# A change to a kernel

A Trainium2 kernel in raw Bass. Each change is traced through the code before it is run; then its result is given, and at the end why.

## The inputs

From the reference program:

~~~python
D_MODEL = 1024
BATCH = 1
SEQ = 256
DEPTH = 1
CTX_LEN = 256
GRID_W = 64
A_HEADS = 4
A_DK = 128
A_DV = 128
A_KW = A_HEADS * A_DK
A_VW = A_HEADS * A_DV
A_CHUNK = 64
B_GROUPS = 4
B_GW = 128
B_W = B_GROUPS * B_GW
B_CHUNK = 2 * GRID_W
D_FF = -(-8 * D_MODEL // (3 * 256)) * 256
N_MOD = 6
EPS = 1e-6
CTX_STATE_COLS = 2 * A_KW + A_VW
SPLIT_IDX = (A_KW, 2 * A_KW, 2 * A_KW + A_VW, 3 * A_KW + A_VW, 3 * A_KW + 2 * A_VW,
             3 * A_KW + 2 * A_VW + B_W, 3 * A_KW + 2 * A_VW + 2 * B_W,
             3 * A_KW + 2 * A_VW + 2 * B_W + D_MODEL)
IN_COLS = 3 * A_KW + 2 * A_VW + 2 * B_W + 2 * D_MODEL
DEPTH_2 = 2
N_MIXERS = 2
N_SB_LAYERS = (DEPTH_2 + 1) // 2
N_MLA_LAYERS = DEPTH_2 // 2
Q_BLOCK = 128
SB_HEADS = 16
SB_HEAD_DIM = D_MODEL // SB_HEADS
MLA_HEADS = 16
MLA_Q_LORA = 256
MLA_KV_LORA = 128
MLA_NOPE_DIM = 64
MLA_ROPE_DIM = 32
MLA_V_DIM = 64
ROPE_THETA = 10000.0
D_FF_2 = 2816
FFN_RESIDUAL_WEIGHT = 0.5
N_NORMS_PER_LAYER = 6
def setup_inputs(seed=0):
    out = dict(first_inputs(seed))
    for name, value in second_inputs(seed + 1).items():
        if name != "x":
            out[name + "_2"] = value
    return out
def setup_inputs(seed=0):
    import zlib
    import numpy as np
    out = dict(_drawn_inputs(seed))
    spreads = {}
    factors = {'ctx': 4.762,
     'c_ctx': 6.229,
     'b_mod': 3.159,
     'g_norm_a': 2.827,
     'ln_v_g': 5.714,
     'ln_v_b': 36.357,
     'b_s': 3.184,
     'mla_q_norm_2': 3.235}
    for name, (base, spread) in spreads.items():
        noise = np.random.default_rng([zlib.crc32(name.encode()), seed]).standard_normal(out[name].shape)
        drawn = base * np.exp(spread * noise) if base else spread * noise
        out[name] = __import__('jax').numpy.asarray(drawn.astype(out[name].dtype))
    for name, factor in factors.items():
        out[name] = (out[name] * factor).astype(out[name].dtype)
    return out
~~~

## The kernel

This version passes the check below. Parts that the changes do not touch are left out, as marked.

~~~python
from contextlib import ExitStack
import concourse.bass as bass
from concourse import mybir
F32 = mybir.dt.float32
F32R = mybir.dt.float32r
I32 = mybir.dt.int32
ALU = mybir.AluOpType
ACT = mybir.ActivationFunctionType
AX = mybir.AxisListType.X
P = 128
T = 256
D = 1024
KD = D // P
# ... lines 14 to 23 left out
C_ID, C_ONE, C_TRI, C_NEG, C_INV, C_SGN, C_SEL, C_END = 0, 128, 256, 384, 512, 513, 514, 516
S_CC, S_BMOD, S_GMIX, S_GFFN, S_GFIN, S_GNA, S_LBG, S_NG2, S_QN, S_KVN, S_END = (
# ... lines 26 to 53 left out
    def sig(self, kind, *of):
        n = self.count[kind] = self.count.get(kind, 0) + 1
        assert self.value.setdefault((kind, *of), n) == n, (kind, of)
        return (self.sems.get(kind), 1)
    def at(self, kind, *of):
        return (self.sems[kind], self.value[kind, *of]) if self.known else (None, 0)
# ... lines 60 to 63 left out
class Ring:
# ... lines 65 to 69 left out
    def take(self, name, free):
        n = len(self.tiles)
        while self.i % n in self.held:
            self.i += 1
        z, self.i = self.i % n, self.i + 1
        before = self.free.get(z)
        self.place[name], self.free[z] = z, free
        return self.tiles[z], before
    def hold(self, name):
        self.held.add(self.place[name])
    def release(self, name):
        self.held.remove(self.place[name])
    def of(self, name):
        return self.tiles[self.place.get(name, 0)]
# ... lines 84 to 92 left out
    def wait_ge(self, sem, value):
        if sem is not None and self.met.get(sem.num, 0) < value:
            self.met[sem.num] = value
            self.eng.wait_ge(sem, value)
def build(nc, a, out):
    plan = weight_plan()
    chunk = {(kind, i): j for j, (kind, i, _) in enumerate(plan)}
    ctx = ExitStack()
    with ctx:
# ... lines 102 to 108 left out
        def sem(name):
            return ctx.enter_context(nc.semaphore(name))
        CST = fixed("CST", C_END)
        SM = fixed("SM", S_END)
        silc_at = (base[0] + 31) // 32 * 32
        SILC = fixed("SILC", 256, shape=[P, 8, 32])
        MOD = fixed("MOD", 96, shape=[P, 48, 2])
        VEC = fixed("VEC", 64)
# ... lines 117 to 120 left out
        X = fixed("X", 2048, shape=[P, 2, 1024])
        XF = at_("XF", [P, KD, T], x_at)
        GROW = [fixed(f"GROW{i}", 1024) for i in range(2)]
# ... lines 124 to 133 left out
        RB = tmp("RB", 0, T, 2)
        SQ = tmp("SQ", 2, T, 7)
        TA = tmp("TA", 7, T, 2)
        SS = at_("SS", [P, 12, P], tmp_at)
        SL = tmp("SL", 0, T, 2)
        GG = tmp("GG", 2, T, 2)
        Y = tmp("Y", 4, 512, 2)
# ... lines 141 to 144 left out
        BANK = Ring([ctx.enter_context(nc.psum_tensor(f"PS{i}", [P, 512], F32)) for i in range(8)])
        IDN = CST[:, C_ID:C_ID + 128]
        ONE = CST[:, C_ONE:C_ONE + 128]
        TRI = CST[:, C_TRI:C_TRI + 128]
        NEGM = CST[:, C_NEG:C_NEG + 128]
        EPSV = VEC[:, 60:61]
# ... lines 151 to 157 stand in the diff
        ROW = ph("ROW", 72, [P, 3, 512])
        WST = ph("WST", 78, [P, 4, P])
        HH = ph("HH", 0, [P, KD, T], F32R)
        HL = ph("HL", 8, [P, KD, T], F32R)
        HCH = ph("HCH", 16, [P, KD, T], F32R)
        HCL = ph("HCL", 24, [P, KD, T], F32R)
# ... lines 164 to 190 left out
        AV = VEC[:, 24:40]
        HV = VEC[:, 44:60]
# ... lines 193 to 203 left out
        XN = Ring([ph(f"XN{i}", 64 + 4 * i, [P, 1024]) for i in range(2)])
        TN = Ring([ph(f"TN{i}", 72 + 2 * i, [P, 512]) for i in range(2)])
# ... lines 206 to 211 left out
        QK = Ring([ph(f"QK{i}", 40 + 2 * i, [P, 2, T]) for i in range(2)])
        AB = Ring([ph(f"AB{i}", 60 + 1.5 * i, [P, 384]) for i in range(4)])
        LNB = Ring([ph(f"LNB{i}", 66 + 1.5 * i, [P, 384]) for i in range(4)])
        SPB = Ring([ph(f"SPB{i}", 72 + 1.5 * i, [P, 384]) for i in range(4)])
        AW = Ring([ph(f"AW{i}", 78 + 1.5 * i, [P, 384]) for i in range(4)])
        NU = at_("NU", [P, 2, P], PB + 57 * KB)
        RK = ph("RK", 58, [P, T])
# ... lines 219 to 231 left out
        PX = Ring([ph(f"PX{i}", 8 + 2 * i, [P, 512]) for i in range(4)])
# ... lines 233 to 237 left out
        PT = Ring([ph(f"PT{i}", 88 + 2 * i, [P, 512]) for i in range(3)])
        MX = Ring([ph(f"MX{i}", 94 + i / 32, [P, 4]) for i in range(6)])
        RD = Ring([ph(f"RD{i}", 94.25 + i / 32, [P, 4]) for i in range(4)])
# ... lines 241 to 250 left out
        def two(t):
            return t.rearrange("p (a b) -> p a b", a=2)
# ... lines 253 to 264 left out
        sig, at = V.sig, V.at
# ... lines 266 to 268 left out
        s_mod = {i: sem(f"s_mod{i}") for i in FIRST}
        s_const, s_ctx, s_xf, s_out = sem("s_const"), sem("s_ctx"), sem("s_xf"), sem("s_out")
        s_row, s_pos, s_x = sem("s_row"), sem("s_pos"), sem("s_xrow")
        s_grow = [sem(f"s_grow{i}") for i in range(2)]
# ... lines 273 to 278 left out
        def after(name):
            return at(*name) if name else (None, 0)
        def bank(name, free):
            tile, before = BANK.take(name, free)
            return tile, after(before)
# ... lines 284 to 289 left out
        def pe_program(pe, e):
# ... lines 291 to 307 left out
            def by_k_step(k, group, xh, xl, ready):
                pe.wait_ge(*ready)
                for kind, i, name, free in group:
                    w, wl, split = weights(kind, 2 * i + k // 4)
                    pe.wait_ge(*split)
                    if k == 0:
                        b, empty = bank(name, free)
                        pe.wait_ge(*empty)
                    b = BANK.of(name)
                    for t in range(2):
                        o_ = b[:, t * T:(t + 1) * T]
                        c = slice(k % 4 * 256 + t * P, k % 4 * 256 + t * P + P)
# ... lines 320 to 325 left out
            def token_chunk(kind, i, name, free, xh, xl, ready):
                b, empty = bank(name, free)
                pe.wait_ge(*ready)
                pe.wait_ge(*empty)
                for t in range(2):
                    for k in range(KD):
                        w, wl, split = weights(kind, 2 * i + k // 4)
                        pe.wait_ge(*split)
                        c = slice(k % 4 * 256, k % 4 * 256 + 256)
# ... lines 335 to 338 left out
            def turned_rows(out_, cols, c0, n):
                for z in range(n):
                    m = e.matmul(out_[:, z * P:(z + 1) * P], cols[:, c0 + z:c0 + z + 1].to_broadcast([P, P]), IDN,
                                 start=True, stop=True)
                return m
            def sums(nm, k0, k1):
                if k0 == 0:
                    b, empty = bank(("st", nm), ("rs", nm))
                    pe.wait_ge(*empty)
                b = BANK.of(("st", nm))
                for k in range(k0, k1):
                    pe.wait_ge(*at("sq", nm, k))
# ... lines 351 to 361 stand in the diff
                        m = e.matmul(b[:, 0:T], CST[:, C_SEL:C_SEL + 1].to_broadcast([P, P]), mr[:, :],
                                     start=True, stop=True)
                    else:
                        for t in range(2):
                            m = e.matmul(b[:, 2 * t:2 * t + 2], mr[:, t * P:(t + 1) * P],
# ... lines 367 to 373 stand in the diff
                    p0 = k % 4 * 32
                    m = e.matmul(b[p0:p0 + 32, 0:T], SILC[:, k, :], w[:, k * T:(k + 1) * T], start=(k < 4),
                                 stop=(k >= 4), skip_group_check=True)
                m.then_inc(*sig("modp", i))
                mods_finish()
                rows.append(i)
            def mod_first(i):
                mod_chunk(i, MC[i], (s_mod[i], 16))
            def mods(*chunks):
                for i in chunks:
                    j = chunk["mod", i]
                    mod_chunk(i, RAW2[slot[j]], (s_raw[slot[j]], 16 * (j // SLOTS + 1)))
                    used[j] = ("modp", i)
            pe.wait_ge(*CONST)
            pe.wait_ge(*at("act", "silc"))
            def gate_group(src, c0, n):
# ... lines 390 to 414 stand in the diff
                    step(k)
            for c in range(2):
                token_chunk("win", 4 + c, ("vt", 0, c), ("vc", 0, c), HH, HL, at("hl", 3))
                token_chunk("win", 4 + c, ("vt", 1, c), ("vc", 1, c), HCH, HCL, at("hcl", 3))
            for c in range(2):
                pair("win", 6 + c, ("pl", "Q", c), ("plc", "Q", c), HH, HL, at("hl", 3))
            def plain(nm, c, i):
                pair("win", i, ("pl", nm, c), ("plc", nm, c), HH, HL, at("hl", 3))
                mods_finish()
            def vb_chunk(c):
                token_chunk("win", 8 + c, ("vb", c), ("vbc", c), HH, HL, at("hl", 3))
            def gla_scores(dr):
                b, empty = bank(("gs", dr), ("gsc", dr))
# ... lines 428 to 437 left out
                for z in range(2):
                    b, empty = bank(("kt", dr, z), ("ktc", dr, z))
# ... lines 440 to 445 left out
            def gla_states(dr):
                b3 = []
                for z in range(3):
                    b, empty = bank(("gst", dr, z), ("ss", dr, 2, 3))
# ... lines 450 to 452 left out
                pe.wait_ge(*at("vc", 1, 1))
# ... lines 454 to 491 left out
            for dr in range(2):
                b, empty = bank(("s0", dr), ("s0c", dr))
                pe.wait_ge(*at("kcc", 3))
                pe.wait_ge(*at("vc", 1, 1))
# ... lines 496 to 553 left out
            for which, (kind, low) in enumerate((("wpa", "al"), ("wpb", "bl"))):
                xh, xl = AH[:, 4 * which:4 * which + 4, :], AL[:, 4 * which:4 * which + 4, :]
                for c in range(2):
                    for t2 in range(2):
                        name = ("mg", which, c, t2)
                        b, empty = bank(name, ("mgd", "a" if which == 0 else "b", c, t2))
                        pe.wait_ge(*at("dve", low))
# ... lines 561 to 570 left out
            def turn(b, h, z):
                o_, empty = bank(("xt", b, h, z), ("tn", b, h, z))
                src = XN.of(("x", h)) if b == 0 else X[:, h, :]
# ... lines 574 to 628 left out
            def out_step(name, kind, xh, xl, low, free):
                def step(p, h):
                    pe.wait_ge(*low(p, h))
                    m = wide((name,), kind, p, h, lambda n: free(h, n), xh[:, p, h * P:(h + 1) * P],
                             xl[:, p, h * P:(h + 1) * P], p == 0, p == KD - 1)
                    if h or p == KD - 1:
                        m.then_inc(*sig(name, p, h))
                        used[chunk[kind, p]] = (name, p, h)
                return step
            def ffn(v):
                def step(p, h):
                    between = None
                    if p >= 7 and p % 4 == 3 and p <= UP + 3:
                        between = turn_gated(v, p // 4 - 1, h)
                        next(between)
                    if p < UP:
                        j, c = p // 4, p % 4
                        pe.wait_ge(*at("xl", v, h, c // 2))
                        m = narrow(("up", v, j, h), "up", UP * FFN[v] + p, h, ("gg", v, j, h), c == 0, c == 3, between)
                        if h or c == 3:
                            m.then_inc(*sig("up", v, p, h))
                        used[chunk["up", UP * FFN[v] + p]] = ("up", v, p, 1)
                    else:
                        d = p - UP
                        pe.wait_ge(*at("gl", v, d // 2, h))
                        m = wide(("dn", v), "down", FT * FFN[v] + d, h,
                                 lambda n: ("y", v + 1, h, n) if v == 0 else ("x", v + 1, h, 0),
                                 GH[:, d, h * P:(h + 1) * P], GL[:, d, h * P:(h + 1) * P], d == 0, d == FT - 1)
                        if between:
                            next(between)
                        if h or d == FT - 1:
                            m.then_inc(*sig("dn", v, d, h))
                        used[chunk["down", FT * FFN[v] + d]] = ("dn", v, d, 1)
# ... lines 662 to 885 left out
            for i in range(2, 9):
# ... lines 887 to 891 left out
                if i == 2:
                    BANK.hold(("mlao_", 0, 0))
                    BANK.hold(("mlao_", 0, 1))
# ... lines 895 to 900 left out
            BANK.release(("mlao_", 0, 0))
            BANK.release(("mlao_", 0, 1))
# ... lines 903 to 909 left out
        def act_program(ac, e):
            cursor = [0]
            def split(last):
                while cursor[0] <= min(last, len(plan) - 1):
                    j = cursor[0]
                    if plan[j][0] == "mod":
                        cursor[0] += 1
                        continue
                    s, c = slot[j], plan[j][2]
                    ac.wait_ge(s_raw[s], 16 * (j // SLOTS + 1))
                    e.activation(WH[s][:, 0:c], RAW[s][:, 0:c], ACT.Copy).then_inc(*sig("hi", j))
                    cursor[0] += 1
            def split_to(kind, i):
                split(chunk[kind, i if kind == "mod" else 2 * i + 1] + 5)
            def rows_in(n):
                e.dma_start(GROW[n % 2][:, :], a["grow"][n:n + 1, :].to_broadcast([P, D])).then_inc(s_grow[n % 2], 16)
            def squares(nm, src, ready):
                for k in range(KD):
                    q, before = SQ.take(("sq", nm, k), ("st", nm, k))
                    ac.wait_ge(*after(before))
                    ac.wait_ge(*ready)
                    e.activation(q[:, :], src[:, k, :], ACT.Square).then_inc(*sig("sq", nm, k))
            def root(nm):
                rb, before = RB.take(("rb", nm), None)
                ac.wait_ge(*at("st", nm, KD - 1))
                e.activation(rb[:, :], BANK.of(("st", nm))[:, 0:T], ACT.Sqrt, bias=EPSV,
                             scale=1.0 / D).then_inc(*sig("rs", nm))
            def modulated(kind, src, dst, z):
# ... lines 938 to 943 stand in the diff
            c2 = SM[:, S_CC:S_CC + 16].rearrange("p (k c) -> p k c", c=2)
            e.activation(SILC[:, :, 0:2], c2, ACT.Silu).then_inc(*sig("act", "silc"))
            e.preload_act_table_set("exp_and_others")
            ac.wait_ge(*at("dve", "lb", 1))
            e.activation(LBV[:, 8:24], LBV[:, 8:24], ACT.Exp).then_inc(*sig("act", "lb e"))
# ... lines 949 to 961 stand in the diff
            split(5)
            rows_in(0)
            for c0, n in ((0, 2), (2, 1), (3, 1)):
                for src, dst in enumerate((FX, FC)):
                    for c in range(c0, c0 + n):
                        ac.wait_ge(*at("fg", src, c))
                        e.activation(dst[:, 2 * c:2 * c + 2, :], two(BANK.of(("fg", src, c))[:, :]),
                                     ACT.Sigmoid).then_inc(*sig("fs", src, c))
                split_to("win", c0 + n - 1)
            for c in range(2):
                for src, dst in enumerate((VTX, VTC)):
                    ac.wait_ge(*at("vt", src, c))
                    e.activation(dst[:, :, c * 256:(c + 1) * 256], two(BANK.of(("vt", src, c))[:, :]),
                                 ACT.Copy).then_inc(*sig("vc", src, c))
                split_to("win", 4 + c)
            for i in range(3):
                e.dma_start(ROW[:, i, :], a["rows"][i:i + 1, :].to_broadcast([P, 512])).then_inc(s_row, 16)
# ... lines 979 to 985 left out
            def plain(dst, nm, c, i, *ready):
                ac.wait_ge(*at("pl", nm, c))
                for r in ready:
                    ac.wait_ge(*r)
                e.activation(dst[:, 2 * c:2 * c + 2, :], two(BANK.of(("pl", nm, c))[:, :]),
                             ACT.Copy).then_inc(*sig("plc", nm, c))
# ... lines 992 to 998 left out
            def vb_chunk(c):
                ac.wait_ge(*at("vb", c))
                e.activation(VB[:, :, c * 256:(c + 1) * 256], two(BANK.of(("vb", c))[:, :]),
                             ACT.Copy).then_inc(*sig("vbc", c))
                split_to("win", 8 + c)
            def gla_logs(dr):
# ... lines 1005 to 1014 left out
                e.activation(AV, c16(PF)[:, :, 63], ACT.Exp).then_inc(*sig("av", dr))
# ... lines 1016 to 1030 left out
            def gla_scores(dr):
# ... lines 1032 to 1034 left out
                e.activation(SC[:, :, :], four(BANK.of(("gs", dr))[:, :]), ACT.Copy).then_inc(*sig("gsc", dr))
                for z in range(2):
# ... lines 1037 to 1039 left out
                    e.activation(KT[:, 2 * z:2 * z + 2, :], two(BANK.of(("kt", dr, z))[:, :]),
                                 ACT.Copy).then_inc(*sig("ktc", dr, z))
            vb_chunk(0)
            for z in range(4):
                ac.wait_ge(*at("kc", z))
                e.activation(Kc[:, 2 * z:2 * z + 2, :], two(BANK.of(("kc", z))[:, :]),
                             ACT.Copy, scale=-1.0).then_inc(*sig("kcc", z))
# ... lines 1047 to 1089 left out
            e.activation(AH[:, 0:4, :], OF[:, :, :], ACT.Copy).then_inc(*sig("act", "ah"))
# ... lines 1091 to 1095 left out
            e.activation(AH[:, 4:8, :], GU[:, :, :], ACT.Copy).then_inc(*sig("act", "bh"))
# ... lines 1097 to 1104 left out
            for which, kind in enumerate(("wpa", "wpb")):
                for c in range(2):
                    if which:
                        for t2 in range(2):
                            mt = 4 * c + 2 * t2
                            ac.wait_ge(*at("mgd", "s", c, t2))
                            e.activation(MH[:, mt:mt + 2, :], MG[:, mt:mt + 2, :],
                                         ACT.Copy).then_inc(*sig("mh", 2 * c + t2))
# ... lines 1113 to 1164 left out
            def gate(v, j, h):
                sl, before = SL.take(("sl", v, j, h), ("gg", v, j, h))
# ... lines 1167 to 1235 left out
            for pr in range(10):
                if 1 <= pr <= 8:
                    hs = (2 * pr - 2, 2 * pr - 1)
                    for h in hs:
                        ab, before = AB.take(("ab", h), ("ln", h))
                        ac.wait_ge(*at("sbs", h))
                        ac.wait_ge(*after(before))
# ... lines 1243 to 1247 left out
                    for h in hs:
                        ln, before = LNB.take(("ln", h), ("sp_", h))
                        ac.wait_ge(*at("ab", h, 1))
                        ac.wait_ge(*after(before))
# ... lines 1252 to 1254 left out
                if 1 <= pr <= 8:
                    for h in hs:
                        aw, before = AW.take(("aw", h), ("sbo", h))
                        ac.wait_ge(*at("sbm", h))
                        ac.wait_ge(*after(before))
# ... lines 1260 to 1263 left out
            e.dma_start(POS[:, :], a["pos"].to_broadcast([P, T])).then_inc(s_pos, 16)
# ... lines 1265 to 1269 left out
            e.activation(KTAB[:, :, :], two(BANK.of(("ktab",))[:, 0:T])[:, :, 64:128],
                         ACT.Copy).then_inc(*sig("act", "ktab"))
# ... lines 1272 to 1280 left out
            def latents_turned(h):
                hs = slice(h * P, (h + 1) * P)
                ac.wait_ge(*at("cg", h))
                e.activation(KR[:, hs], BANK.of(("ct", h))[:, 384:512], ACT.Copy, scale=MSC).then_inc(*sig("kr", h))
                e.activation(CH[:, :, hs], TN.of(("cg", h))[:, 0:384].rearrange("p (a b) -> p a b", a=3),
                             ACT.Copy).then_inc(*sig("ch", h))
# ... lines 1287 to 1300 left out
            def values_kept_of(h, n):
                ac.wait_ge(*at("vl", h, n))
                ac.wait_ge(*at("dve", "v ones"))
                e.activation(heads_of(VA, h, n), BANK.of(("vl", h, n))[:, :].rearrange("p (a b) -> p a b", b=64),
                             ACT.Copy).then_inc(*sig("act", "vl", h))
            def weighed(h, i):
                px, before = PX.take(("px", h, i), ("mt", h, i))
                b, mx = BANK.of(("ms", h, i)), MX.of(("mx", h, i))
                ac.wait_ge(*at("mx", h, i))
                ac.wait_ge(*after(before))
# ... lines 1311 to 1315 left out
            def weights_turned(h, i):
                pt, before = PT.take(("pt", h, i), ("mo", h, i))
                ac.wait_ge(*at("mt", h, i))
                ac.wait_ge(*after(before))
                e.activation(pt[:, :], BANK.of(("mt", h, i))[:, :], ACT.Copy).then_inc(*sig("pt", h, i))
            def mixed_turned(h, z):
                ac.wait_ge(*at("ott", h, z))
                e.activation(MOH[:, 4 * z:4 * z + 4, h * P:(h + 1) * P], four(BANK.of(("ott", h, z))[:, :]),
                             ACT.Copy).then_inc(*sig("oh", 5, h, z))
# ... lines 1325 to 1376 left out
        def dve_program(dv, e):
            cursor = [0]
            def split(last):
                while cursor[0] <= min(last, len(plan) - 1):
                    j = cursor[0]
                    if plan[j][0] == "mod":
                        cursor[0] += 1
                        continue
                    s, c = slot[j], plan[j][2]
                    dv.wait_ge(*at("hi", j))
                    e.tensor_tensor(WL[s][:, 0:c], RAW[s][:, 0:c], WH[s][:, 0:c].bitcast(F32),
                                    ALU.subtract).then_inc(*sig("lo", j))
# ... lines 1389 to 1417 stand in the diff
                dv.wait_ge(*at("modp", i))
                dv.wait_ge(*after(before))
                e.tensor_copy(mr[:, :], BANK.of(("modp", i))[:, 0:T]).then_inc(*sig("mr", i))
                rows.append(i)
            def mods(*chunks):
# ... lines 1423 to 1442 stand in the diff
                                ALU.subtract).then_inc(*sig(kind + "l", z))
            e.memset(EPSV, EPS)
            e.memset(EPS4, 4 * EPS)
            e.memset(PIV, 1.5707963267948966)
            e.memset(SILC[:, :, :], 0.0).then_inc(*sig("dve", "eps"))
            dv.wait_ge(*CONST)
            g0, g1 = SM[:, S_LBG:S_LBG + 8], SM[:, S_LBG + 8:S_LBG + 16]
            e.tensor_tensor(L(0), g0, g1, ALU.max).then_inc(*sig("dve", "lb", 0))
# ... lines 1451 to 1457 stand in the diff
            e.reciprocal(L(3), L(0)).then_inc(*sig("dve", "lb", 3))
            dv.wait_ge(*at("dve", "lb", 3))
# ... lines 1460 to 1490 stand in the diff
                for src, dst in enumerate((FX, FC)):
                    for c in range(c0, c0 + n):
                        dv.wait_ge(*at("fs", src, c))
                        for t in range(2):
                            i = 2 * c + t
                            e.tensor_scalar(dst[:, i, :], dst[:, i, :], OMLB(i), LB(i), ALU.mult,
                                            ALU.add).then_inc(*sig("fm", src, i))
# ... lines 1498 to 1501 left out
            for i in range(8):
                e.tensor_tensor_scan(Pc[:, i, :], ONE[:, 0:1].to_broadcast([P, T]), Lc[:, i, :], 0.0, ALU.mult,
                                     ALU.add).then_inc(*sig("dve", "pcs", i))
            split_to("win", 6)
            for i in range(4):
                dv.wait_ge(*at("dve", "pcs", i))
                e.tensor_scalar(Pc[:, i, :], Pc[:, i, :], -1.0, Pc[:, i, T - 1:T], ALU.mult,
                                ALU.add).then_inc(*sig("dve", "pcr", i))
# ... lines 1510 to 1515 left out
            def plain(i):
                mods_finish()
# ... lines 1518 to 1524 left out
            def gla_sums(dr):
                F = FX[:, 4 * dr:4 * dr + 4, :]
                dv.wait_ge(*at("lg", dr))
                e.tensor_scalar(F, F, -1.0, 1.0, ALU.mult, ALU.add).then_inc(*sig("dve", "k1", dr))
# ... lines 1529 to 1531 left out
                for h in range(4):
                    e.tensor_tensor_scan(PF[:, h, :], RM[:, :], LG[:, h, :], 0.0, ALU.mult,
                                         ALU.add).then_inc(*sig("pf", dr, h))
# ... lines 1535 to 1564 left out
            def gla_states(dr):
                b3 = [BANK.of(("gst", dr, z)) for z in range(3)]
                dv.wait_ge(*at("gst", dr))
                dv.wait_ge(*at("av", dr))
# ... lines 1569 to 1571 left out
                for z, n in enumerate([0, 1, 2] if dr == 0 else [3, 2, 1]):
                    for h in range(4):
# ... lines 1574 to 1577 left out
                        e.scalar_tensor_tensor(SS[:, 3 * h + z, :], prev, AV[:, 4 * h + n:4 * h + n + 1], b[:, c:c + P],
                                               ALU.mult, ALU.add).then_inc(*sig("ss", dr, z, h))
            def gla_out(dr):
                dv.wait_ge(*at("go", dr))
                for t in range(2):
# ... lines 1583 to 1585 left out
                    else:
                        dv.wait_ge(*at("o", 0, t))
                        e.tensor_tensor(O[:, t, :], O[:, t, :], b[:, :], ALU.add).then_inc(*sig("o", 1, t))
# ... lines 1589 to 1626 left out
            e.tensor_reduce(ST[:, 40:48], eight(OSQ), AX, ALU.add).then_inc(*sig("dve", "on"))
# ... lines 1628 to 1631 left out
            for t in range(2):
# ... lines 1633 to 1637 left out
                e.tensor_tensor(GV[:, t, :], GV[:, t, :], ROW[:, 1, :], ALU.add).then_inc(*sig("dve", "lnv", t, 2))
# ... lines 1639 to 1661 left out
            for g in range(4):
                ta, before = TA.take(("sgd", g), ("sgm", g))
                dv.wait_ge(*at("sg", g))
                dv.wait_ge(*after(before))
                e.tensor_tensor(two(ta[:, :]), two(BANK.of(("sg", g))[:, 0:T]),
                                ROW[:, 2, g * P:(g + 1) * P].unsqueeze(1).to_broadcast([P, 2, P]),
                                ALU.add).then_inc(*sig("sgd", g))
# ... lines 1669 to 1681 left out
            mods_finish()
            for which, kind in enumerate(("wpa", "wpb")):
                for c in range(2):
                    for t2 in range(2):
                        mt = 4 * c + 2 * t2
                        v = two(BANK.of(("mg", which, c, t2))[:, :])
                        dv.wait_ge(*at("mg", which, c, t2))
                        if which == 0:
# ... lines 1690 to 1692 left out
                        else:
# ... lines 1694 to 1696 left out
                            dv.wait_ge(*at("mgd", "b", c, t2))
                            e.tensor_tensor(MG[:, mt:mt + 2, :], MG[:, mt:mt + 2, :], GB[:, mt:mt + 2, :],
                                            ALU.add).then_inc(*sig("mgd", "s", c, t2))
                            dv.wait_ge(*at("mh", 2 * c + t2))
                            dv.wait_ge(*at("mgd", "s", c, t2))
# ... lines 1702 to 1708 stand in the diff
                dv.wait_ge(*come)
                if b < 2:
                    dv.wait_ge(*at("mod", 12 * b + 11))
                for n in (1, 0):
                    y, before = Y.take(("y", b, h, n), ("xa" if b < 2 else "x", b, h, n))
                    dv.wait_ge(*after(before))
# ... lines 1715 to 1718 left out
                if b < 2:
                    dv.wait_ge(s_x, 16)
                    for n in (1, 0):
                        x = X[:, h, n * 512:(n + 1) * 512]
                        dv.wait_ge(*at("y", b, h, n))
                        e.tensor_tensor(x, x, Y.of(("y", b, h, n))[:, :], ALU.add).then_inc(*sig("xa", b, h, n))
            def sum_of(b, h):
                sta = STA[:, 2 * b + h, :]
                if b >= 2:
                    dv.wait_ge(*at("sq", b, h, 1))
                    e.tensor_tensor(sta[:, 2:3], sta[:, 0:1], sta[:, 1:2], ALU.add).then_inc(*sig("rr", b, h, "sum"))
# ... lines 1730 to 1732 left out
            def renewed(b, h, n):
                c = slice(n * 512, (n + 1) * 512)
                x, r = X[:, h, c], STA[:, 2 * b + h, 4:5]
                dv.wait_ge(*at("rr", b, h))
                if b == 0:
                    if n == 0:
                        XN.take(("x", h), None)
                    m = e.tensor_scalar(XN.of(("x", h))[:, c], x, r, None, ALU.mult)
                elif b == 1:
                    dv.wait_ge(s_grow[0], 32)
                    m = e.scalar_tensor_tensor(x, x, r, GROW[0][:, c], ALU.mult, ALU.mult)
                else:
                    dv.wait_ge(*at("y", b, h, n))
                    m = e.scalar_tensor_tensor(x, Y.of(("y", b, h, n))[:, :], r, x, ALU.mult, ALU.add)
                m.then_inc(*sig("x", b, h, n))
            def scaled(b, h, z):
                tn, before = TN.take(("tn", b, h, z), ("xl", b, h, z))
                k0 = 4 * z
# ... lines 1751 to 1757 stand in the diff
                if b == 0:
                    dv.wait_ge(*at("tn", b, h, z))
                    e.tensor_tensor(four(tn[:, :]), four(tn[:, :]), bc(MOD[:, 24 + k0:28 + k0, 0], P),
                                    ALU.add).then_inc(*sig("tm", h, z))
            def turned(b, h, z):
                s = (slice(4 * z, 4 * z + 4), slice(h * P, (h + 1) * P))
# ... lines 1764 to 1799 left out
            def gate(v, j, h):
                gg, before = GG.take(("gg", v, j, h), ("gt", v, j, h))
                dv.wait_ge(*at("sl", v, j, h))
                dv.wait_ge(*after(before))
# ... lines 1804 to 1829 left out
            def angles():
# ... lines 1831 to 1833 left out
                e.tensor_scalar(ANG[:, :], ANG[:, :], CST[:, C_INV:C_INV + 1], None, ALU.mult).then_inc(*sig("dve", "ang", 1))
                dv.wait_ge(*at("dve", "ang", 1))
                e.tensor_scalar(NN[:, :], ANG[:, :], 0.15915494309189535, 12582912.0, ALU.mult,
                                ALU.add).then_inc(*sig("dve", "ang", 2))
                dv.wait_ge(*at("dve", "ang", 2))
                e.tensor_scalar(NM[:, :], NN[:, :], 12582912.0, None, ALU.subtract).then_inc(*sig("dve", "ang", 3))
                for z, c in enumerate((6.28125, 0.0019340515136718750, 1.2556659146e-06)):
                    dv.wait_ge(*at("dve", "ang", 3 + z))
                    e.scalar_tensor_tensor(ANG[:, :], NM[:, :], -c, ANG[:, :], ALU.mult,
                                           ALU.add).then_inc(*sig("dve", "ang", 4 + z))
# ... lines 1844 to 1870 left out
            for pr in range(10):
                if 1 <= pr <= 8:
                    for h in (2 * pr - 2, 2 * pr - 1):
                        sp, before = SPB.take(("sp_", h), ("sbm", h))
                        dv.wait_ge(*at("ln", h))
                        dv.wait_ge(*after(before))
                        e.scalar_tensor_tensor(sp[:, :], BANK.of(("sbs", h))[:, 0:384], 0.0, LNB.of(("ln", h))[:, :],
                                               ALU.max, ALU.add).then_inc(*sig("sp_", h))
                if pr >= 2:
                    heads_out(pr - 2)
                if pr < 8:
                    qk, before = QK.take(("qk", pr), ("sbs", 2 * pr + 1))
                    b, rb = BANK.of(("sqk", pr)), RK
                    dv.wait_ge(*at("sqk", pr))
                    dv.wait_ge(*at("rkc", 2))
                    dv.wait_ge(*after(before))
                    e.scalar_tensor_tensor(qk[:, 0, :], b[:, 0:T], 0.125, rb[:, :], ALU.mult,
                                           ALU.mult).then_inc(*sig("qk", pr, 0))
                    e.tensor_tensor(qk[:, 1, :], b[:, T:2 * T], rb[:, :], ALU.mult).then_inc(*sig("qk", pr, 1))
# ... lines 1890 to 1902 left out
            def latents(h):
# ... lines 1904 to 1915 left out
                e.tensor_tensor(four(CN[:, h, 384:512]), KRT[:, h, 0:32].unsqueeze(1).to_broadcast([P, 4, 32]),
                                KRT[:, h, 32:64].unsqueeze(1).to_broadcast([P, 4, 32]),
                                ALU.add).then_inc(*sig("cn", h, 3))
            def latents_gained(h):
                cg, before = TN.take(("cg", h), ("cl", h))
                dv.wait_ge(*at("ct", h))
                dv.wait_ge(*after(before))
                e.tensor_tensor(cg[:, 0:384].rearrange("p (a b) -> p a b", a=3),
                                BANK.of(("ct", h))[:, 0:384].rearrange("p (a b) -> p a b", a=3),
                                bc(SM[:, S_QN:S_QN + 3], P), ALU.mult).then_inc(*sig("cg", h))
# ... lines 1926 to 1939 left out
            def greatest(h, i):
                mx, before = MX.take(("mx", h, i), ("ex", h, i, 1 if h else 3))
                dv.wait_ge(*at("ms", h, i))
                dv.wait_ge(*after(before))
                v = (two if h else four)(BANK.of(("ms", h, i))[:, :])
                e.tensor_reduce(mx[:, 0:2 if h else 4], v, AX, ALU.max, negate=True).then_inc(*sig("mx", h, i))
            def mixed(h, g):
                rd, before = RD.take(("rd", h, g), ("ot", h, g))
                v = BANK.of(("mo", h, g))[:, 0:260].rearrange("p (a b) -> p a b", b=65)
                dv.wait_ge(*at("mo", h, 2 * g + 1 if h else g))
                dv.wait_ge(*after(before))
# ... lines 1951 to 2013 left out
        def pool_program(po, e):
            def causal(dst, step, pattern, compare):
                return e.affine_select(out=dst, in_=dst, compare_op=compare, fill=0.0, base=0, pattern=pattern,
                                       channel_multiplier=-step)
# ... lines 2018 to 2023 left out
            for pr in range(1, 9):
                for h in (2 * pr - 2, 2 * pr - 1):
                    po.wait_ge(*at("sp_", h))
                    for z, o in enumerate((0, 256)):
                        causal(SPB.of(("sp_", h))[:, o:o + P], 1, [[1, P]], ALU.is_gt).then_inc(*sig("spm", h, z))
                for h in (2 * pr - 2, 2 * pr - 1):
                    po.wait_ge(*at("aw", h))
# ... lines 2031 to 2038 stand in the diff
            def weights(j):
                kind, i, cols = plan[j]
                if j >= SLOTS:
                    sp.wait_ge(*at(*used[j - SLOTS]))
                elif j >= 2:
                    sp.wait_ge(*at("modp", FIRST[j - 2]))
                n = PARTS.get(kind, 2)
                src = a[kind][i // n][:, i % n * cols:(i % n + 1) * cols]
# ... lines 2047 to 2060 stand in the diff
                sp.wait_ge(*at("x", 7, h, 1))
                e.dma_start(out[:, h, :], X[:, h, :]).then_inc(s_out, 16)
            sp.wait_ge(s_out, 32)
        programs = (pe_program, act_program, dve_program, pool_program, sp_program)
        for program in programs:
            program(Port(Pass()), Pass())
        for kind in V.kinds():
# ... lines 2068 to 2072 left out
def kernel(**inputs):
# ... lines 2074 to 2086 left out
    def rows(w):
# ... lines 2088 to 2097 left out
    cst = np.zeros((P, C_END), np.float32)
    cst[:, C_ID:C_ID + P] = np.eye(P)
    cst[:, C_ONE:C_ONE + P] = 1
    cst[:, C_TRI:C_TRI + P] = np.tril(np.ones((P, P)))
    cst[:, C_NEG:C_NEG + P] = np.triu(np.full((P, P), NEG), 1)
    inv = (np.float32(10000.0) ** (-np.arange(0, 32, 2, dtype=np.float32) / np.float32(32))).astype(np.float32)
    cst[:, C_INV] = np.tile(inv, 8)
    cst[:, C_SGN] = np.tile(np.repeat([-1.0, 1.0], 16), 4)
    cst[:, C_SEL:C_SEL + 2] = np.tile(np.eye(32, 2), (4, 1))
    cc = np.stack([vec(g["c"][0]), vec(g["c_ctx"])], axis=2).reshape(P, 16)
    small = np.concatenate(
# ... lines 2109 to 2160 left out
~~~

## The check

Each version is built for the chip and then run in the instruction-level simulator with its race detector on. The run must end, and the outputs must be finite and agree with the reference within bounds. A version can fail by a data race, a semaphore race, a deadlock, NaN or inf, wrong values, a read of memory that it has not written, or a refusal by the build. The simulator fills memory that was never written with NaN and refuses most reads of bytes that still belong to an earlier tile.

## Change 1, to the kernel above

~~~diff
--- before.py
+++ after.py
@@ -151,7 +151,7 @@
         PIV = VEC[:, 61:62]
         EPS4 = VEC[:, 62:63]
         RAW2 = [at_(f"RAW2_{i}", [P, 2048], slot_at + 8192 * i) for i in range(SLOTS)]
-        FIRST = (4, 5, 6, 7, 0, 1, 2, 3)
+        FIRST = (4, 0, 5, 1, 6, 2, 7, 3)
         MC = {i: at_(f"MC{i}", [P, 2048], slot_at + 8192 * z) for z, i in enumerate(FIRST)}
         XC = ph("XC", 80, [P, KD, T])
         MR = Ring([at_(f"MR{i}", [P, T], tmp_at + 9216 + 1024 * i) for i in range(2)])
@@ -351,11 +351,13 @@
                     e.matmul(b[:, 0:T], ONE, SQ.of(("sq", nm, k))[:, :], start=(k == 0), stop=(k == KD - 1),
                              skip_group_check=True).then_inc(*sig("st", nm, k))
             rows = []
+            def mr_kept(i):
+                return at("act", "mr", i) if i in FIRST else at("mr", i)
             def mods_finish():
                 while rows:
                     i = rows.pop(0)
                     b, empty = bank(("modt", i), ("mod", i))
-                    pe.wait_ge(*at("mr", i))
+                    pe.wait_ge(*mr_kept(i))
                     pe.wait_ge(*empty)
                     mr = MR.of(("mr", i))
                     if i // 4 in (2, 5):
@@ -367,7 +369,7 @@
                                          CST[:, C_SEL:C_SEL + 2], start=True, stop=True)
                     m.then_inc(*sig("modt", i))
             def mod_chunk(i, w, come):
-                b, empty = bank(("modp", i), ("mr", i))
+                b, empty = bank(("modp", i), ("act", "mr", i) if i in FIRST else ("mr", i))
                 pe.wait_ge(*come)
                 pe.wait_ge(*empty)
                 for k in range(KD):
@@ -390,25 +392,28 @@
                 group = [("win", c0 + z, ("fg", src, c0 + z), ("fs", src, c0 + z)) for z in range(n)]
                 xh, xl, low = ((HH, HL, "hl"), (HCH, HCL, "hcl"))[src]
                 return lambda k: by_k_step(k, group, xh, xl, at(low, k // 2))
-            sums("nx", 0, 4)
+            sums("nx", 0, 8)
             mod_first(4)
-            sums("nx", 4, 8)
+            mod_first(0)
             mod_first(5)
-            mod_first(6)
-            mod_first(7)
-            mods_finish()
-            mod_first(0)
-            mods_finish()
-            sums("nc", 0, 8)
             mod_first(1)
             mods_finish()
             step = gate_group(0, 0, 2)
-            for z in range(4):
-                step(2 * z)
-                step(2 * z + 1)
-                if z < 2:
-                    mod_first(2 + z)
-                    mods_finish()
+            for k in range(4):
+                step(k)
+            for c in range(2):
+                BANK.hold(("fg", 0, c))
+            sums("nc", 0, 8)
+            mod_first(6)
+            mod_first(2)
+            mods_finish()
+            mod_first(7)
+            mod_first(3)
+            mods_finish()
+            for k in range(4, 8):
+                step(k)
+            for c in range(2):
+                BANK.release(("fg", 0, c))
             for src, c0, n in ((1, 0, 2), (0, 2, 1), (1, 2, 1), (0, 3, 1), (1, 3, 1)):
                 step = gate_group(src, c0, n)
                 for k in range(KD):
@@ -938,6 +943,13 @@
                 ac.wait_ge(*at("dve", kind + "m", 2 * z + 1))
                 e.activation(dst[:, 2 * z:2 * z + 2, :], src[:, 2 * z:2 * z + 2, :],
                              ACT.Copy).then_inc(*sig(kind + "h", z))
+            def mod_rows(i):
+                mr, before = MR.take(("mr", i), ("modt", i))
+                ac.wait_ge(*at("modp", i))
+                ac.wait_ge(*after(before))
+                e.activation(mr[:, :], BANK.of(("modp", i))[:, 0:T], ACT.Copy).then_inc(*sig("act", "mr", i))
+            e.dma_start(SM[:, :], a["small"]).then_inc(s_const, 16)
+            e.dma_start(CST[:, :], a["cst"]).then_inc(s_const, 16)
             e.preload_act_table_set("silu_and_others")
             ac.wait_ge(*at("dve", "eps"))
             ac.wait_ge(*CONST)
@@ -949,13 +961,22 @@
             squares("nx", XF, (s_xf, 16))
             e.preload_act_table_set("sqrt_and_others")
             root("nx")
+            mod_rows(4)
+            split(0)
+            mod_rows(0)
+            split(1)
+            mod_rows(5)
             modulated("h", XF, HH, 0)
+            mod_rows(1)
+            modulated("h", XF, HH, 1)
             squares("nc", XC, (s_ctx, 16))
-            split(1)
+            split(3)
             root("nc")
-            modulated("h", XF, HH, 1)
-            split(3)
+            mod_rows(6)
+            mod_rows(2)
             modulated("h", XF, HH, 2)
+            mod_rows(7)
+            mod_rows(3)
             modulated("h", XF, HH, 3)
             for z in range(4):
                 modulated("hc", XC, HCH, z)
@@ -1389,29 +1410,30 @@
                     cursor[0] += 1
             def split_to(kind, i):
                 split(chunk[kind, i if kind == "mod" else 2 * i + 1] + 5)
-            def invert(nm, src):
+            def invert(nm):
                 rb = RB.of(("rb", nm))
                 dv.wait_ge(*at("rs", nm))
                 e.reciprocal(rb[:, :], rb[:, :]).then_inc(*sig("dve", nm, "r"))
+            def normed(nm, src, z):
+                s = src[:, 2 * z:2 * z + 2, :]
                 dv.wait_ge(*at("dve", nm, "r"))
-                for z in range(4):
-                    s = src[:, 2 * z:2 * z + 2, :]
-                    e.tensor_tensor(s, s, rb[:, :].unsqueeze(1).to_broadcast([P, 2, T]),
-                                    ALU.mult).then_inc(*sig("dve", nm, z))
+                e.tensor_tensor(s, s, RB.of(("rb", nm))[:, :].unsqueeze(1).to_broadcast([P, 2, T]),
+                                ALU.mult).then_inc(*sig("dve", nm, z))
             rows = []
+            def mod_added(i):
+                dv.wait_ge(*at("modt", i))
+                b = BANK.of(("modt", i))
+                if i // 4 in (2, 5):
+                    n, c = i // 4 // 3, slice(i % 4 * T, i % 4 * T + T)
+                    dv.wait_ge(s_grow[n], 16)
+                    e.tensor_tensor(GROW[n][:, c], b[:, 0:T], GROW[n][:, c], ALU.add).then_inc(*sig("mod", i))
+                else:
+                    e.tensor_tensor(MOD[:, 2 * i:2 * i + 2, :], two(b[:, 0:4]),
+                                    SM[:, S_BMOD + 2 * i:S_BMOD + 2 * i + 2].unsqueeze(2).to_broadcast([P, 2, 2]),
+                                    ALU.add).then_inc(*sig("mod", i))
             def mods_finish():
                 while rows:
-                    i = rows.pop(0)
-                    dv.wait_ge(*at("modt", i))
-                    b = BANK.of(("modt", i))
-                    if i // 4 in (2, 5):
-                        n, c = i // 4 // 3, slice(i % 4 * T, i % 4 * T + T)
-                        dv.wait_ge(s_grow[n], 16)
-                        e.tensor_tensor(GROW[n][:, c], b[:, 0:T], GROW[n][:, c], ALU.add).then_inc(*sig("mod", i))
-                    else:
-                        e.tensor_tensor(MOD[:, 2 * i:2 * i + 2, :], two(b[:, 0:4]),
-                                        SM[:, S_BMOD + 2 * i:S_BMOD + 2 * i + 2].unsqueeze(2).to_broadcast([P, 2, 2]),
-                                        ALU.add).then_inc(*sig("mod", i))
+                    mod_added(rows.pop(0))
             def mod_rows(i):
                 mods_finish()
                 mr, before = MR.take(("mr", i), ("modt", i))
@@ -1423,20 +1445,25 @@
                 for i in chunks:
                     mod_rows(i)
                     split_to("mod", i)
-            def scale_of(name, dst, gcol, mcol, which):
-                e.tensor_scalar(VEC[:, dst:dst + 8], MOD[:, mcol:mcol + 8, which], 1.0, None,
-                                ALU.add).then_inc(*sig("dve", name + "+"))
-                dv.wait_ge(*at("dve", name + "+"))
-                e.tensor_tensor(VEC[:, dst:dst + 8], VEC[:, dst:dst + 8], SM[:, gcol:gcol + 8],
-                                ALU.mult).then_inc(*sig("dve", name))
-            def modulated(kind, src, av, which, dh, dl, z):
-                nm = "nc" if which else "nx"
-                dv.wait_ge(*at("dve", nm, z))
-                dv.wait_ge(*at("dve", "vc" if which else "va"))
+            def scale_of(name, dst, gcol, mcol, which, n):
+                e.tensor_scalar(VEC[:, dst:dst + n], MOD[:, mcol:mcol + n, which], 1.0, None,
+                                ALU.add).then_inc(*sig("dve", name, dst, "+"))
+                dv.wait_ge(*at("dve", name, dst, "+"))
+                e.tensor_tensor(VEC[:, dst:dst + n], VEC[:, dst:dst + n], SM[:, gcol:gcol + n],
+                                ALU.mult).then_inc(*sig("dve", name, dst))
+            def gains(z):
+                mod_added(4 + z)
+                dv.wait_ge(*at("mod", 4 + z))
+                scale_of("va", 2 * z, S_GMIX + 2 * z, 8 + 2 * z, 0, 2)
+                scale_of("vc", 8 + 2 * z, S_GMIX + 2 * z, 8 + 2 * z, 1, 2)
+            def modulated(kind, src, av, which, z):
+                dv.wait_ge(*at("dve", "nc" if which else "nx", z))
+                dv.wait_ge(*at("dve", "vc" if which else "va", av + 2 * z))
                 dv.wait_ge(*at("mod", z))
                 for k in range(2 * z, 2 * z + 2):
                     e.tensor_scalar(src[:, k, :], src[:, k, :], VEC[:, av + k:av + k + 1], MOD[:, k, which:which + 1],
                                     ALU.mult, ALU.add).then_inc(*sig("dve", kind + "m", k))
+            def low(kind, src, dh, dl, z):
                 dv.wait_ge(*at(kind + "h", z))
                 s = slice(2 * z, 2 * z + 2)
                 e.tensor_tensor(dl[:, s, :], src[:, s, :], dh[:, s, :].bitcast(F32),
@@ -1451,7 +1478,6 @@
             dv.wait_ge(*at("dve", "lb", 0))
             e.tensor_tensor(L(1), g0, L(0), ALU.subtract)
             e.tensor_tensor(L(2), g1, L(0), ALU.subtract).then_inc(*sig("dve", "lb", 1))
-            mod_rows(4)
             dv.wait_ge(*at("act", "lb e"))
             e.tensor_tensor(L(0), L(1), L(2), ALU.add).then_inc(*sig("dve", "lb", 2))
             dv.wait_ge(*at("dve", "lb", 2))
@@ -1460,31 +1486,38 @@
             e.tensor_tensor(L(4), L(1), L(3), ALU.mult).then_inc(*sig("dve", "lb", 4))
             dv.wait_ge(*at("dve", "lb", 4))
             e.tensor_scalar(L(5), L(4), -1.0, 1.0, ALU.mult, ALU.add).then_inc(*sig("dve", "lb", 5))
-            mod_rows(5)
-            invert("nx", XF)
-            mod_rows(6)
-            mod_rows(7)
-            mods_finish()
-            dv.wait_ge(*at("mod", 7))
-            scale_of("va", 0, S_GMIX, 8, 0)
-            scale_of("vc", 8, S_GMIX, 8, 1)
-            mod_rows(0)
-            mods_finish()
-            modulated("h", XF, 0, 0, HH, HL, 0)
+            invert("nx")
+            normed("nx", XF, 0)
+            normed("nx", XF, 1)
+            gains(0)
+            split(0)
+            mod_added(0)
+            modulated("h", XF, 0, 0, 0)
             split(1)
-            mod_rows(1)
-            mods_finish()
-            modulated("h", XF, 0, 0, HH, HL, 1)
-            invert("nc", XC)
+            low("h", XF, HH, HL, 0)
+            gains(1)
+            mod_added(1)
+            modulated("h", XF, 0, 0, 1)
+            normed("nx", XF, 2)
+            low("h", XF, HH, HL, 1)
+            normed("nx", XF, 3)
             split(3)
-            mod_rows(2)
-            mods_finish()
-            modulated("h", XF, 0, 0, HH, HL, 2)
-            mod_rows(3)
-            mods_finish()
-            modulated("h", XF, 0, 0, HH, HL, 3)
+            invert("nc")
+            gains(2)
+            mod_added(2)
+            modulated("h", XF, 0, 0, 2)
+            normed("nc", XC, 0)
+            low("h", XF, HH, HL, 2)
+            gains(3)
+            mod_added(3)
+            modulated("h", XF, 0, 0, 3)
+            normed("nc", XC, 1)
+            low("h", XF, HH, HL, 3)
             for z in range(4):
-                modulated("hc", XC, 8, 1, HCH, HCL, z)
+                modulated("hc", XC, 8, 1, z)
+                if z < 2:
+                    normed("nc", XC, z + 2)
+                low("hc", XC, HCH, HCL, z)
             split(5)
             dv.wait_ge(*at("dve", "lb", 5))
             for c0, n in ((0, 2), (2, 1), (3, 1)):
@@ -1702,7 +1735,7 @@
                             e.tensor_tensor(ML[:, mt:mt + 2, :], MG[:, mt:mt + 2, :], MH[:, mt:mt + 2, :].bitcast(F32),
                                             ALU.subtract).then_inc(*sig("ml", 2 * c + t2))
                     split_to(kind, c)
-            scale_of("vf", 40, S_GFFN, 32, 0)
+            scale_of("vf", 40, S_GFFN, 32, 0, 8)
             def updates(b, h):
                 (banks, end), (grow, come) = block_end(b, h), rows_of(b)
                 dv.wait_ge(*end)
@@ -1751,7 +1784,7 @@
                 dv.wait_ge(*at("xt", b, h, z))
                 dv.wait_ge(*after(before))
                 if b == 0:
-                    dv.wait_ge(*at("dve", "vf"))
+                    dv.wait_ge(*at("dve", "vf", 40))
                 g = VEC[:, 40 + k0:44 + k0] if b == 0 else G2(*BEFORE[b], k0, 4)
                 e.tensor_tensor(four(tn[:, :]), four(BANK.of(("xt", b, h, z))[:, :]), bc(g, P),
                                 ALU.mult).then_inc(*sig("tn", b, h, z))
@@ -2031,8 +2064,6 @@
                     for z, o in enumerate((0, 256)):
                         causal(AW.of(("aw", h))[:, o:o + P], 1, [[1, P]], ALU.is_gt).then_inc(*sig("awm", h, z))
         def sp_program(sp, e):
-            e.dma_start(SM[:, :], a["small"]).then_inc(s_const, 16)
-            e.dma_start(CST[:, :], a["cst"]).then_inc(s_const, 16)
             def modulation(*chunks):
                 for i in chunks:
                     e.dma_start(MC[i][:, :], a["mod"][i]).then_inc(s_mod[i], 16)
@@ -2047,14 +2078,14 @@
                 dst = RAW2[slot[j]] if kind == "mod" else RAW[slot[j]]
                 e.dma_start(dst[:, 0:cols], src).then_inc(s_raw[slot[j]], 16)
             e.dma_start(XF[:, :, :], a["xf"]).then_inc(s_xf, 16)
-            modulation(4, 5, 6, 7, 0)
-            e.dma_start(XC[:, :, :], a["ctx"]).then_inc(s_ctx, 16)
+            modulation(4, 0)
             weights(0)
             weights(1)
-            modulation(1)
+            modulation(5, 1)
+            e.dma_start(XC[:, :, :], a["ctx"]).then_inc(s_ctx, 16)
             weights(2)
             weights(3)
-            modulation(2, 3)
+            modulation(6, 2, 7, 3)
             for j in range(4, len(plan)):
                 weights(j)
             for h in range(2):
~~~

### Trace

1. The hunks in order:
 - `FIRST` becomes `(4, 0, 5, 1, 6, 2, 7, 3)`, which permutes the `MC` addresses.
 - PE gets `mr_kept`; the `modp` banks of `FIRST` chunks are now freed by `("act", "mr", i)`.
 - PE start is reordered: all of `sums("nx")`, then mods 4, 0, 5, 1, gate steps 0-3, `BANK.hold`, `sums("nc")`, mods 6, 2, 7, 3, steps 4-7, release.
 - ACT gets `mod_rows`, the two constant DMAs and reordered splits.
 - DVE: `invert`/`normed`, `mod_added`, `gains` and `low` are split out, `scale_of` takes a width, and the start is reordered.
 - The `vf` call and its wait are renamed.
 - SP loses the constant DMAs and reorders its loads.

2. MC addresses. Does a weight load land on an unread `MC`? `MC` z sits at `slot_at + 8192 * z` with `i = FIRST[z]`, and the load waits `sp.wait_ge(*at("modp", FIRST[j - 2]))`. Both use the same tuple, so the address-to-wait pairing survives. Loads 2 to 9 wait on modp 4, 0, 5, 1, 6, 2, 7, 3, the order in which PE signals them. Loads 0 and 1 waited on no modp before either. `slot` itself is left out.

3. SP order. Mod 4, mod 0, w0, w1, mod 5, mod 1 and `XC` go out without a modp wait. Load 2 then needs modp 4 and load 3 needs modp 0. PE needs `s_mod` 4 and 0, the constants, silc, ACT's squares nx and its banks for those. Mods 6, 2, 7, 3 are issued afterwards, and modp 4 and 0 do not depend on them. No cycle here.

4. Banks, eight in the ring. Takes run: st nx 0, modp4 1, modp0 2, modt4 3, modp5 4, modt0 5, modp1 6, modt5 7, modt1 back to 0 (freed by rs nx). fg(0,0) takes bank 1 after act mr 4, and fg(0,1) takes bank 2 after act mr 0; both are held. Then st nc takes 3 (mod 4), modp6 takes 4 (act mr 5), modp2 takes 5 (mod 0), modt6 takes 6 (act mr 1), modt2 takes 7 (mod 5), modp7 takes 0 (mod 1). modp3 skips 1 and 2 through `while self.i % n in self.held` and takes 3 after rs nc. modt7 takes 4 (act mr 6) and modt3 takes 5 (act mr 2). Every reuse names the old tile's last reader.

5. After release, fg(1,0) and fg(1,1) take 6 and 7 after mod 6 and mod 2, fg(0,2) takes 0 after act mr 7, and fg(1,2) takes 1 after fs(0,0). Do the held accumulators lose their bits to another `start=True`? The Trainium skill states that a first matmul clears only its own bank and quadrants; no intervening matmul uses banks 1 or 2.

6. MR ring, two slots. ACT takes 4, 0, 5, 1, 6, 2, 7, 3 into slots 0, 1, 0, 1 and so on. mr 5 waits modt 4, mr 1 waits modt 0, mr 6 waits modt 5, mr 3 waits modt 2. The later DVE `mod_rows` takes inherit modt 7 and modt 3. PE reads after `mr_kept`. The engine switch is covered by the ring's free names, since `act_program` is traced before `dve_program`. ACT reading PSUM and writing SBUF with Copy is legal, and the skill lists copy as a filler function of every table set.

7. Early ACT/PE/DVE interplay. ACT does squares nx, then root nx after st nx 7. mr 4 needs modp 4; `split(0)` needs w0; mr 0 needs modp 0; mr 5 needs modp 5 and modt 4. DVE `gains(0)` needs modt 4, `split(0)` needs hi 0, and `mod_added(0)` needs modt 0, which needs mr 0. ACT `modulated("h", XF, HH, 0)` follows DVE hm 1. mr 1 precedes ACT's second `modulated`, so modt 1, and with it DVE `mod_added(1)`, can proceed.

8. Squares nc is the tight spot. `SQ` has 7 tiles; nx used indices 0-7, so nc k=7 is index 15, slot 1, whose previous holder is nc k=0. It waits `("st", "nc", 0)`, and PE now reaches that only after steps 0-3. Those need hl 0, hl 1 and the splits of the chunks for k < 4. DVE `low` 1 stands before its `split(3)`, and ACT's second `modulated` stands before squares nc, so the hl part closes.

9. Which chunks do steps 0-3 use? `weights(kind, 2 * i + k // 4)` with i = 0, 1 gives win 0 and win 2. ACT has split only plan entries 0 and 1 by then. If win 2 were plan entry 2, then ACT `split(3)` waits behind squares nc, squares nc waits on PE, and PE waits on lo 2: a cycle. If the plan runs win 0, win 2, win 1, win 3, steps 0-3 need entries 0 and 1 only. `weight_plan` is left out, so this cannot be settled. Both `split(1)` and the break at k = 4 fit the interleaved order, but they do not prove it.

10. With the interleaved order the rest runs. ACT `split(3)` needs loads 2 and 3; root nc needs st nc 7; mr 6 and mr 2 follow modp 6 and 2. DVE passes `split(3)`, `invert("nc")`, `gains(2)` and `mod_added(2)`. ACT's third `modulated` comes before mr 7, and DVE `gains(3)` comes after `low` 2, which needs only hh 2. mr 7 and mr 3 then release modt 7 and modt 3.

11. DVE data. `normed` waits the reciprocal; `modulated` waits `nx`/`nc` z, mod z and `av + 2 * z`. `gains(z)` signs `va` at 0, 2, 4, 6 and `vc` at 8, 10, 12, 14, equal to the waited names. It fills two columns per z from MOD columns 8 + 2z, which is what `mod_added(4 + z)` writes, with a wait on that `mod`. For hc, nc 0 and 1 are normalised earlier, nc 2 and 3 in trips 0 and 1. `low` waits hh/hch, which follows hm 2z+1. All of mods 0-7 get `mod_added` once.

12. In-place hazards. `normed` on XF follows `rs nx`, after ACT's squares and PE's sums; XC likewise through `rs nc`. `vf` is signed and waited as `("dve", "vf", 40)`.

13. Constant DMAs on ACT. Two increments of 16 on one semaphore; ACT issues both before its own `CONST` wait, and DVE and PE wait too. ACT's wait on `eps` comes from DVE memsets that need no constants.

14. Forecast: the printed waits order every moved access. The riskiest access is the last `SQ` write of nc, closed by `("st", "nc", 0)` provided that steps 0-3 use plan entries 0 and 1. A deadlock is the leading alternative; a pass is expected.

Verdict before the run: it passes the check (chance of passing: 80 in 100).

### Result

The version passed the check. It also gave the right result on a Trainium2 chip.

## Why change 1 passed

A near version deadlocked:

~~~text
DeadlockException: Deadlock detected!
simulate(): machine quiescent with 61 timeline(s) still parked — deadlock:
  core 0 I-11085: parked on SemWait { wait: SyncWait { sync_type: semaphore, id: 129, ant_name: Some("s_modt"), wait_mode: sem_ge_imm, wait_value: Some(7), wait_reg: None }, receive_overhead_ns: 7 }
  core 0 I-13496: parked on SemWait { wait: SyncWait { sync_type: semaphore, id: 181, ant_name: Some("s_gsc"), wait_mode: sem_ge_imm, wait_value: Some(1), wait_reg: None }, receive_overhead_ns: 35 }
[cut]
~~~

From that version to this one:

~~~diff
--- before.py
+++ after.py
@@ -402,4 +402,6 @@
             for k in range(4):
                 step(k)
+            for c in range(2):
+                BANK.hold(("fg", 0, c))
             sums("nc", 0, 8)
             mod_first(6)
@@ -411,4 +413,6 @@
             for k in range(4, 8):
                 step(k)
+            for c in range(2):
+                BANK.release(("fg", 0, c))
             for src, c0, n in ((1, 0, 2), (0, 2, 1), (1, 2, 1), (0, 3, 1), (1, 3, 1)):
                 step = gate_group(src, c0, n)
~~~

The easiest place to break is the PE's bank ring. After steps 0-3, fg(0,0) and fg(0,1) hold half-finished sums in banks 1 and 2. The PE then takes st nc 3, modp6 4, modp2 5, modt6 6, modt2 7, modp7 0, and the next take, for `mod_first(3)`, would be bank 1.

That bank is freed only by `("fs", 0, 0)`, ACT's sigmoid, which waits for the finished group. The group finishes in `for k in range(4, 8):`, later on the same PE queue. `BANK.hold(("fg", 0, c))` makes `take` skip 1 and 2, so modp3 gets bank 3, freed by rs nc, and modt7 and modt3 get 4 and 5.

The near version lacks only the hold and release loops. Its message shows a wait on `s_modt` for 7. The PE signals modt in the order 4, 0, 5, 1, 6, 2, 7, 3, so 7 is chunk 7's modt, issued inside `mod_first(3)` after modp3. A PE stuck on modp3's bank never gives it. The parked waiter is likely DVE's `mod_added(7)` from `gains(3)`; the message does not name the engine. The deciding rule, that a queue must not wait for a bank whose release needs its own later work, comes from the code.

The trace in hindsight. Step 4 decided it: "modp3 skips 1 and 2" is the take that blocks without the hold, and its bank count recounts correctly. It did not say what would follow without the skip, and step 14 named the last `SQ` write as riskiest instead; the near version's message fits the bank ring. Step 9 rested on the left-out `weight_plan`: the pass shows that no cycle arises there, as expected if win 0 and win 2 are plan entries 0 and 1. Step 2's "Loads 2 to 9" rested on `SLOTS`, which is not printed.

To carry over. When other bank-taking work is moved into the middle of a PE accumulation, count the ring forward and check that no take reaches a bank whose release needs the rest of that accumulation, or that the bank is held meanwhile.
